# A change to a kernel

A Trainium2 kernel in raw Bass. Each change is traced through the code before it is run; then its result is given, and at the end why.

## The inputs

From the reference program:

~~~python
D_MODEL = 1024
BATCH = 1
SEQ = 1024
DEPTH = 1
HEAD_DIM = 64
Q_BLOCK = 128
CONV_WIDTH = 3
CONV_CH = 256
DSA_HEADS = 4
IDX_HEADS = 4
IDX_DIM = 64
DSA_TOPK_MAX = 256
FOX_HEADS = 4
SWA_HEADS = 4
SWA_KV_HEADS = 2
WINDOW = 128
N_BRANCH = 4
BRANCH_WIDTH = 256
D_FF = -(-8 * D_MODEL // (3 * 256)) * 256
RMS_EPS = 1e-6
N_MOD = 6
IN_SIZES = (
    CONV_CH, CONV_CH, CONV_CH,
    DSA_HEADS * HEAD_DIM, HEAD_DIM, HEAD_DIM,
    IDX_HEADS * IDX_DIM, IDX_DIM, IDX_HEADS,
    FOX_HEADS * HEAD_DIM, FOX_HEADS * HEAD_DIM, FOX_HEADS * HEAD_DIM, FOX_HEADS,
    SWA_HEADS * HEAD_DIM, SWA_KV_HEADS * HEAD_DIM, SWA_KV_HEADS * HEAD_DIM,
    N_BRANCH * D_MODEL,
)
IN_WIDTH = sum(IN_SIZES)
kernel_name = "hybrid_gated_parallel_mixers"
_drawn_inputs = setup_inputs
def setup_inputs(seed: int = 0) -> dict:
    key = jax.random.key(seed)
    ks = jax.random.split(key, 16)
    nrm = lambda k, shape, s: jax.random.normal(k, shape, jnp.float32) * s
    return {
        "x": nrm(ks[0], (BATCH, SEQ, D_MODEL), 1.0),
        "c": nrm(ks[1], (BATCH, D_MODEL), 1.0),
        "w_ada": nrm(ks[2], (DEPTH, D_MODEL, N_MOD * D_MODEL), 0.5 * D_MODEL ** -0.5),
        "b_ada": nrm(ks[3], (DEPTH, N_MOD * D_MODEL), 0.02),
        "norm_g": 1.0 + nrm(ks[4], (DEPTH, 4, D_MODEL), 0.05),
        "w_in": nrm(ks[5], (DEPTH, D_MODEL, IN_WIDTH), D_MODEL ** -0.5),
        "conv_w": nrm(ks[6], (DEPTH, CONV_WIDTH, CONV_CH), CONV_WIDTH ** -0.5),
        "fox_bias": 2.0 + nrm(ks[7], (DEPTH, FOX_HEADS), 0.5),
        "swa_sinks": nrm(ks[8], (DEPTH, SWA_HEADS), 0.5),
        "w_branch": nrm(ks[9], (DEPTH, N_BRANCH, BRANCH_WIDTH, D_MODEL), BRANCH_WIDTH ** -0.5),
        "w_o": nrm(ks[10], (DEPTH, D_MODEL, D_MODEL), D_MODEL ** -0.5),
        "w_gate": nrm(ks[11], (DEPTH, D_MODEL, D_FF), D_MODEL ** -0.5),
        "w_up": nrm(ks[12], (DEPTH, D_MODEL, D_FF), D_MODEL ** -0.5),
        "w_down": nrm(ks[13], (DEPTH, D_FF, D_MODEL), D_FF ** -0.5),
    }
def setup_inputs(seed=0):
    import zlib
    import numpy as np
    out = dict(_drawn_inputs(seed))
    spreads = {}
    factors = {'fox_bias': 2.905, 'swa_sinks': 8.0}
    for name, (base, spread) in spreads.items():
        noise = np.random.default_rng([zlib.crc32(name.encode()), seed]).standard_normal(out[name].shape)
        drawn = base * np.exp(spread * noise) if base else spread * noise
        out[name] = __import__('jax').numpy.asarray(drawn.astype(out[name].dtype))
    for name, factor in factors.items():
        out[name] = (out[name] * factor).astype(out[name].dtype)
    return out
~~~

## The kernel

This version passes the check below. Parts that the changes do not touch are left out, as marked.

~~~python
from contextlib import ExitStack, contextmanager
import concourse.bass as bass
from concourse import mybir
F32 = mybir.dt.float32
F32R = mybir.dt.float32r
BF16 = mybir.dt.bfloat16
ALU = mybir.AluOpType
ACT = mybir.ActivationFunctionType
P = 128
D = 1024
L = 1024
KT = D // P
TT = L // P
HALF = 512
HD = 64
HEADS = 4
BW = 256
BT = BW // P
FF = -(-8 * D // (3 * 256)) * 256
FT = FF // P
FG = FT // 2
# ... lines 22 to 29 left out
VN = 456
T_IDX, T_CONV, T_FOX, T_SWA, T_AFS = 0, 3, 9, 13, 16
T_DSA = T_AFS + 3 * KT
T_GD = T_DSA + 2
# ... lines 34 to 41 stand in the diff
FFN_FIRST = (0, 1, 3, 5, 2, 4)
ADA_LATE = [(chunk, k) for k in range(KT) for chunk in (2, 3, 4)] + [(2, KT)] + [(5, k) for k in range(KT + 1)]
# ... lines 44 to 48 left out
class Order:
    def __init__(self, eng, sem):
        self.eng, self.sem, self.base, self.k = eng, sem, 0, 0
    def mark(self, ins):
        ins.then_inc(self.sem, 1)
        self.k += 1
    def wait(self):
        self.eng.wait_ge(self.sem, self.base + self.k)
    def then_wait(self, ins):
        self.mark(ins)
        self.wait()
    @contextmanager
    def loop(self, n, per):
        start = self.base + self.k
        with self.eng.Fori(0, n) as i:
            self.base, self.k = start + i * per, 0
            yield i
            assert self.k == per, (self.k, per)
        self.base, self.k = start + n * per, 0
def build(nc, x, w_z, w_v, w_gates, w_o, w_ffn, w_ada, cols, rows, per_head, consts, window_bias, distance, out):
    with ExitStack() as ctx:
        def sb(name, shape, dt=F32):
            return ctx.enter_context(nc.sbuf_tensor(name, shape, dt))
# ... lines 72 to 84 stand in the diff
        col_pack = sb("col_pack", [P, 62])
# ... lines 86 to 102 left out
        lf = sb("lf", [P, 3, TT * HEADS])
# ... lines 104 to 114 stand in the diff
        conv_w = col_pack[:, 56:62].rearrange("p (c k) -> p c k", c=2)
        fox_b, sinks = head_pack[:, 0:4], head_pack[:, 4:8]
        h_hi, h_lo = h_t[:, 0], h_t[:, 1]
# ... lines 118 to 124 left out
        sc_at, at = {}, TT * VN
# ... lines 126 to 132 left out
        x1 = region_b[:, :].rearrange("p (t n) -> p t n", t=8)
# ... lines 134 to 140 left out
        act2 = [sig, prj]
        def y_hi(buf):
            return y_t[:, buf, 0]
        def y_lo(buf):
            return y_t[:, buf, 1]
# ... lines 146 to 162 left out
        fox_keys = [(stacks[T_FOX + 2 + i][1], (stacks[T_FOX + 2 + i][2][0], odd_lo[:, :])) for i in range(2)]
# ... lines 164 to 169 stand in the diff
        s_pack = sem("s_pack")
# ... lines 171 to 174 left out
        s_raw = [sem("s_raw0"), sem("s_raw1")]
        s_rawv = [sem("s_rawv0"), sem("s_rawv1")]
        s_w_hi = sem("s_w_hi")
        s_w_lo = sem("s_w_lo")
# ... lines 179 to 189 left out
        s_h = sem("s_h")
        s_v = sem("s_v")
        s_vn = sem("s_vn")
        s_z = sem("s_z")
# ... lines 194 to 218 left out
        s_t = sem("s_t")
# ... lines 220 to 237 left out
        s_x1 = sem("s_x1")
        s_silu2 = sem("s_silu2")
# ... lines 240 to 245 stand in the diff
        s_yroot = sem("s_yroot")
# ... lines 247 to 251 left out
        fox_units = [("fox", b, 2 * pair + j) for pair in range(2) for b in reversed(range(TT)) for j in range(2)]
# ... lines 253 to 255 left out
        def group_of(u):
            kind, b, h = units[u]
# ... lines 258 to 303 left out
        def _(sp):
# ... lines 305 to 312 left out
            def tile_load(T, src, i=0, step=0):
                if T >= 2:
                    sp.wait_ge(s_w_lo, T - 1 + i * step)
                sp.dma_start(raw[:, T % 2, 0:src.shape[-1]], src).then_inc(s_raw[T % 2], 16)
# ... lines 317 to 357 left out
            sp.wait_ge(s_spill, 16 * KT)
            for dt in range(KT):
                sp.dma_start(z[:, dt], mix_dram[:, dt, :]).then_inc(s_refill, 16)
            for row in range(2):
                sp.dma_start(g_row[row], rows[2 + row:3 + row, :].partition_broadcast(P)).then_inc(s_rows, 16)
            for k in range(KT):
# ... lines 364 to 366 left out
                tile_load(T, w_gates[3 * KT + T - T_GD] if T < T_WO else w_o[T - T_WO])
            for T in range(T_WO + 2, T_FFN):
                tile_load(T, w_o[T - T_WO])
            sp.wait_ge(s_mod, 4)
            sp.wait_ge(s_g_row, 2)
# ... lines 372 to 391 stand in the diff
                    c = slice(half * HALF, (half + 1) * HALF)
                    mm = product(o, w_t[:, slot, 0, w], w_t[:, slot, 1, w], m_hi[:, k, c], m_lo[:, k, c],
                                 k == 0, k == n - 1)
                    if read is not None:
                        mm.then_inc(read, 1)
                    if between is not None:
                        between(k)
                return mm
            def turn_x(t):
# ... lines 401 to 403 left out
                for k in range(KT):
                    mm = pe.transpose(ps[:, 2 * (t % 2) + k // 4, (k % 4) * P:(k % 4 + 1) * P],
# ... lines 406 to 671 left out
            pe.wait_ge(s_x1, 4)
# ... lines 673 to 675 left out
            pe.wait_ge(s_x1, 5)
# ... lines 677 to 679 left out
            pe.wait_ge(s_x1, 6)
# ... lines 681 to 683 left out
            second_values_read(3)
# ... lines 685 to 695 stand in the diff
                    pe.wait_ge(s_a if up else s_silu2, n - 1)
                if j >= 2:
                    hi, lo = wide_a[:, 2 * (j - 2)], wide_a[:, 2 * (j - 2) + 1]
                else:
                    hi, lo = w_t[:, (T_FFN + j) % 2, 0], w_t[:, (T_FFN + j) % 2, 1]
                c = slice(half * HALF, (half + 1) * HALF)
                for k in range(KT):
                    w = slice(k * P, (k + 1) * P)
# ... lines 704 to 728 stand in the diff
            first_half(0, 0)
            pe.wait_ge(s_x1, 8)
            norm_x1(7)
            pe.wait_ge(s_w_lo, T_FFN + 2)
            second_values_read(5)
            first_half(1, 0)
            for j in range(2, 4):
                pe.wait_ge(s_w_lo, T_FFN + j + 1)
                first_half(j, 0)
# ... lines 738 to 752 stand in the diff
            def split_hi(T, i=0, step=0, n=None):
                act.wait_ge(s_raw[T % 2], 16 * (T // 2 + 1) + i * (8 * step))
                if T >= 2:
                    act.wait_ge(s_z, 2 * (T - 1) + i * (2 * step))
                n = n or width(T)
                act.activation(w_t[:, T % 2, 0, 0:n], raw[:, T % 2, 0:n], ACT.Copy).then_inc(s_w_hi, 1)
            def z_half(T, half):
                if half == 0:
                    split_hi(T + 1)
                act.wait_ge(s_z, 2 * T + half + 1)
                if T in stacks:
                    c = slice(half * HALF, (half + 1) * HALF)
                    if T == T_FOX and half == 0:
                        act.wait_ge(s_conv, BT)
                    if T == T_FOX + 2 and half == 0:
                        act.wait_ge(s_key_out, 32)
                    for rows_, dst, _ in stack_parts(T):
                        ins = act.activation(dst[rows_, c], ps[rows_, half, :], ACT.Copy, scale=stack_scale(T))
# ... lines 771 to 791 left out
            def square_sum(src, col, squares):
                order.then_wait(act.activation(squares, src, ACT.Square, accum_out=stat[:, col:col + 1]))
            def banks(b):
                return ps[:, b:b + 2, :].rearrange("p a n -> p (a n)")
# ... lines 796 to 936 left out
            def first_split(j):
                T = T_FFN + j
# ... lines 939 to 945 stand in the diff
            def o_root(t):
                act.wait_ge(s_z, 2 * (T_WO + t + 1))
                square_sum(o_banks(t).rearrange("p a (b n) -> p a b n", b=2), TT + t, waste)
                roots(TT + t, TT + t + 1, s_oroot)
            def x1_root(t):
                act.wait_ge(s_x1, t + 1)
                square_sum(x1[:, t].rearrange("p (a b n) -> p a b n", a=2, b=2), 2 * TT + t, waste)
                roots(2 * TT + t, 2 * TT + t + 1, s_root)
            def h_values(t):
                act.wait_ge(s_ht, TT + t + 1)
                act.wait_ge(s_h, 2 * (TT + t))
                for kk in range(KT // 2, KT):
                    ins = act.activation(h_tmp[:, kk * P:(kk + 1) * P],
# ... lines 959 to 978 left out
            first_split(2)
# ... lines 980 to 1036 stand in the diff
            order = Order(pool, pool_order)
            pool.memset(eps[:, :], EPS).then_inc(s_mix, 1)
            def split_lo(T, i=0, step=0, n=None):
                n = n or width(T)
                pool.wait_ge(s_w_hi, T + 1 + i * step)
                pool.tensor_tensor(w_t[:, T % 2, 1, 0:n], raw[:, T % 2, 0:n],
                                   w_t[:, T % 2, 0, 0:n].bitcast(F32), ALU.subtract).then_inc(s_w_lo, 1)
            def h_lo_part(v):
                pool.wait_ge(s_h_hi, v + 1)
                t, kh = (v // 2) % TT, v % 2
                at = (slice(None), slice(4 * kh, 4 * kh + 4), slice(t * P, (t + 1) * P))
                pool.tensor_tensor(h_lo[at], h_tmp[:, kh * HALF:(kh + 1) * HALF].rearrange("p (k n) -> p k n", k=4),
                                   h_hi[at].bitcast(F32), ALU.subtract).then_inc(s_h, 1)
            part = vw_half[0]
# ... lines 1051 to 1136 left out
            def first_split_lo(j):
                T = T_FFN + j
# ... lines 1139 to 1148 stand in the diff
            for t in range(TT):
                h_lo_part(2 * (TT + t))
# ... lines 1151 to 1190 stand in the diff
        @block.vector
        def _(dve):
            order = Order(dve, dve_order)
            dve.wait_ge(s_pack, 48)
            dve.tensor_copy(ident_b[:, :], ident)
            order.mark(dve.tensor_copy(tri_b[:, :], tri))
            def ada(n, k, dst):
                dve.wait_ge(s_ada[n % 3], 16 * (n // 3 + 1))
                src, s = ada_raw[n % 3], silu_c[:, k:k + 1] if k < KT else 1.0 / P
                if k == 0:
                    ins = dve.tensor_scalar(dst, src, s, None, ALU.mult)
                else:
                    dve.wait_ge(s_ada_used, n - (2 if 2 * KT <= n < ADA_G1 else 0))
                    ins = dve.scalar_tensor_tensor(dst, src, s, dst, ALU.mult, ALU.add)
# ... lines 1205 to 1467 left out
            def second_norm(t):
                dve.wait_ge(s_root, TT + t + 1)
                c = 2 * TT + t
                order.then_wait(dve.reciprocal(rstd[:, c:c + 1], root[:, c:c + 1]))
# ... lines 1472 to 1477 left out
            for t, turned in ((3, (0,)), (4, (1, 2)), (5, (3,)), (6, (4,)), (7, (5,))):
                residual(t)
                for u in turned:
                    h_values(TT + u, 2)
# ... lines 1482 to 1511 stand in the diff
                ffn_group(i, False)
# ... lines 1513 to 1518 stand in the diff
    import numpy as np
# ... lines 1520 to 1539 left out
    at = [sum(sizes[:i]) for i in range(len(sizes))]
# ... lines 1541 to 1564 left out
        gate, up = ([tile(w, span(f * P)) for f in (2 * i, 2 * i + 1)] for w in (w_gate, w_up))
        ffn += [gate[0], up[0], down[0], gate[1], down[1], up[1]]
    w_ffn = np.stack(ffn)
# ... lines 1568 to 1590 left out
~~~

## The check

Each version is built for the chip and then run in the instruction-level simulator with its race detector on. The run must end, and the outputs must be finite and agree with the reference within bounds. A version can fail by a data race, a semaphore race, a deadlock, NaN or inf, wrong values, a read of memory that it has not written, or a refusal by the build. The simulator fills memory that was never written with NaN and refuses most reads of bytes that still belong to an earlier tile. The race detector takes semaphore waits and drains, with what follows from them, as order. Queue order serves between TensorE's matmuls and transposes, except in the row-tile case below; on another engine it does not order a compute instruction's write after an earlier compute instruction's read, whatever the distance. It also counts as data races, when nothing orders them, two engines on one PSUM bank and 32-partition quadrant, reads included; two matmuls from different row tiles of one tiling mode into one bank and quadrant; and two Pool instructions in which different Q7 cores both read or both write the same 16 partitions, the cores being counted from each operand's start partition. A wait on an engine's compute instruction covers its earlier compute instructions. Most reads of SBUF or PSUM bytes last written under another tensor's name are refused, padding included.

## Change 1, to the kernel above

~~~diff
--- before.py
+++ after.py
@@ -34,8 +34,11 @@
 T_WO = T_GD + KT
 T_FFN = T_WO + KT
 GT = (KT + BT) * P
-FFN_AT = (0, 1, 3, 5)
-FFN_AHEAD = ((1,), (2, 3), (4, 5), (6,))
+PIECES = (0, 3, 1, 5, 2, 4)
+SLOTS = 6
+OPERANDS, STEPS = 18, 14
+STEP_BANK = (0, 1, 2, 1, 3, 0, 3)
+STEP_NEW = (True, True, True, False, True, False, False)
 WO_BANK = (0, 2, 4, 6, 2, 0, 4, 6)
 NORM_BANK = (0, 4, 6, 2, 0, 2, 4, 6)
 WO_TOGETHER = 3
@@ -72,13 +75,17 @@
         def sem(name):
             return ctx.enter_context(nc.semaphore(name))
         h_t = sb("h_t", [P, 2, KT, L], F32R)
+        w_t_at = nc.sbuf_base
+        h_t_at = w_t_at - 2 * KT * L * 4
         w_t = sb("w_t", [P, 2, 2, GT], F32R)
         y_t_at = nc.sbuf_base
         y_t = sb("y_t", [P, 2, 2, BT, L], F32R)
         raw = sb("raw", [P, 2, GT])
         region_a_at = nc.sbuf_base
         region_a = sb("region_a", [P, 8 * L])
+        region_b_at = nc.sbuf_base
         region_b = sb("region_b", [P, 8 * L])
+        region_c_at = nc.sbuf_base
         region_c = sb("region_c", [P, 2 * L])
         region_d_at = nc.sbuf_base
         region_d = sb("region_d", [P, L])
@@ -104,11 +111,17 @@
         stack_a = nc.alloc_sbuf_tensor_at("stack_a", [P, 4, L], F32R, offset=region_a_at)
         odd_lo = nc.alloc_sbuf_tensor_at("odd_lo", [P, L], F32R, offset=region_d_at)
         wide_a = nc.alloc_sbuf_tensor_at("wide_a", [P, 8, L], F32R, offset=region_a_at)
+        wide_b = nc.alloc_sbuf_tensor_at("wide_b", [P, 4, 4, HALF], F32R, offset=region_b_at)
+        slot_c = nc.alloc_sbuf_tensor_at("slot_c", [P, L], F32R, offset=region_c_at)
+        h_f = nc.alloc_sbuf_tensor_at("h_f", [P, 2, KT, L], F32, offset=h_t_at)
+        w_f = nc.alloc_sbuf_tensor_at("w_f", [P, 4 * GT], F32, offset=w_t_at)
+        y_f = nc.alloc_sbuf_tensor_at("y_f", [P, 2, 2, BT, L], F32, offset=y_t_at)
         ya_back = nc.alloc_sbuf_tensor_at("ya_back", [P, BT, L], F32, offset=y_t_at + BT * L * 4)
         ps = ctx.enter_context(nc.psum_tensor("ps", [P, 8, HALF], F32))
         ya_dram = nc.dram_tensor("ya_dram", (P, BT, L), F32, kind="Internal").ap()
         key_dram = nc.dram_tensor("key_dram", (HD, 2, L), F32, kind="Internal").ap()
         mix_dram = nc.dram_tensor("mix_dram", (P, KT, L), F32, kind="Internal").ap()
+        x1_dram = nc.dram_tensor("x1_dram", (P, TT, D), F32, kind="Internal").ap()
         ident, tri, upper, ones, minus = (const[:, i, :] for i in range(5))
         c_col, g0_col, g2_col = col_pack[:, 0:8], col_pack[:, 8:16], col_pack[:, 16:24]
         bias_col = [col_pack[:, 24 + 8 * i:32 + 8 * i] for i in range(4)]
@@ -164,6 +177,39 @@
         stack_order = sorted(stacks)
         wo_at = [(ys[2 * k], ys[2 * k + 1]) for k in range(4)] + [(wide_a[:, 2 * k], wide_a[:, 2 * k + 1]) for k in range(4)]
         waste = w_t[:, :, :, D:GT]
+        w_flat = w_t[:, :, :, :].rearrange("p a b n -> p (a b n)")
+        slot_of = [w_flat[:, n * L:(n + 1) * L] for n in range(SLOTS - 1)] + [slot_c[:, :]]
+        slot_hi, slot_lo = [s[:, 0:HALF] for s in slot_of], [s[:, HALF:L] for s in slot_of]
+        slot_f = [w_f[:, n * L + HALF:(n + 1) * L] for n in range(SLOTS - 1)] + [region_c[:, HALF:L]]
+        raw_at = [raw[:, 0, 0:D], raw[:, 1, 0:D], region_d[:, :]]
+        def h_block(kh, half):
+            at = (slice(None), slice(4 * kh, 4 * kh + 4), slice(half * HALF, (half + 1) * HALF))
+            return (h_hi[at], h_lo[at]), (h_f[:, 0][at], h_f[:, 1][at])
+        (b11, b11_f), (b12, b12_f), (b21, b21_f), (b22, b22_f) = (h_block(kh, half) for kh in (0, 1) for half in (0, 1))
+        wide_f = region_b[:, :].rearrange("p (a c n) -> p a c n", a=4, c=4)
+        t1, t2 = (wide_b[:, 0], wide_b[:, 1]), (wide_b[:, 2], wide_b[:, 3])
+        t1_f, t2_f = (wide_f[:, 0], wide_f[:, 1]), (wide_f[:, 2], wide_f[:, 3])
+        t3, t3_f = b12, b12_f
+        t4, t4_f = (tuple(y[:, 1, a].rearrange("p b (c n) -> p (b c) n", c=2) for a in range(2)) for y in (y_t, y_f))
+        step_moving = (b11, t2, t4, t3, t1, b21, b22)
+        act_hi, act_lo = y_f[:, 0, 0], y_f[:, 0, 1]
+        def quarter(a, f, half):
+            return a[:, f, half * HALF:(half + 1) * HALF]
+        LATE = ((1, 0), (1, 1), (0, 0), (0, 1))
+        PAIR = ((0, 1), (2, 0))
+        def operand(n):
+            if n >= 14:
+                return raw_at[1 + (n - 14) % 2][:, (n - 14) // 2 * HALF:(n - 14) // 2 * HALF + HALF]
+            g, s = n // 7, n % 7
+            a, b = PAIR[g]
+            if s == 1:
+                return slot_f[n % SLOTS]
+            src = raw_at[b if s in (2, 4) else a]
+            return src[:, HALF:L] if s in (2, 5, 6) else src[:, 0:HALF]
+        def count(i, per, k, ahead=0):
+            return i * per + (per * (ahead - 1) + k)
+        def made(i, n, ahead=0):
+            return count(i, OPERANDS, 4 + n + 1, ahead)
         rows_of = [slice(0, HD), slice(HD, P)]
         def lo_halves(T):
             return 2 * sum(t < T for t in stack_order)
@@ -240,6 +286,25 @@
         s_a = sem("s_a")
         s_a_hi = sem("s_a_hi")
         s_a_lo = sem("s_a_lo")
+        s_x1_out = sem("s_x1_out")
+        s_x1_in = [sem("s_x1_in0"), sem("s_x1_in1")]
+        s_piece = [sem(f"s_piece{n}") for n in range(3)]
+        s_slot_hi = sem("s_slot_hi")
+        s_slot_lo = sem("s_slot_lo")
+        s_combined = sem("s_combined")
+        s_step = sem("s_step")
+        s_first = sem("s_first")
+        s_u = sem("s_u")
+        s_silu3 = sem("s_silu3")
+        s_act = sem("s_act")
+        s_act_hi = sem("s_act_hi")
+        s_act_lo = sem("s_act_lo")
+        s_t1_sum = sem("s_t1_sum")
+        s_t2_sum = sem("s_t2_sum")
+        s_t3_sum = [sem("s_t3_sum_dve"), sem("s_t3_sum_pool")]
+        s_t4_sum = sem("s_t4_sum")
+        s_t_hi = {n: sem(f"s_t{n}_hi") for n in (1, 2, 3, 4)}
+        s_t_lo = {n: sem(f"s_t{n}_lo") for n in (1, 2, 3, 4)}
         s_y = sem("s_y")
         s_yf = sem("s_yf")
         s_zero = sem("s_zero")
@@ -372,20 +437,49 @@
             for t in range(TT):
                 sp.dma_start(x1[:, t], x[t * P:(t + 1) * P, :]).then_inc(s_xt[t], 16)
             for j, m in enumerate(FFN_FIRST):
+                if j == 4:
+                    for t in range(TT):
+                        sp.wait_ge(s_x1, t + 1)
+                        sp.dma_start(x1_dram[:, t, :], x1[:, t]).then_inc(s_x1_out, 16)
                 tile_load(T_FFN + j, w_ffn[m])
-            with sp.Fori(1, FG) as i:
-                for j in range(6):
-                    tile_load(T_FFN + j, w_ffn[i * 6 + j], i, 6)
+            def piece_load(i, p, ahead=0):
+                m = PIECES[p] + 6 * ahead
+                sp.dma_start(raw_at[p % 3], w_ffn[i * 6 + m]).then_inc(s_piece[p % 3], 16)
+            sp.wait_ge(s_slot_lo, 4)
+            piece_load(1, 0)
+            piece_load(1, 1)
+            sp.wait_ge(s_a_lo, 4)
+            piece_load(1, 2)
+            def group_pieces(i, last):
+                sp.wait_ge(s_slot_lo, made(i, 6))
+                piece_load(i, 3)
+                piece_load(i, 4)
+                sp.wait_ge(s_slot_lo, made(i, 13))
+                piece_load(i, 5)
+                if last:
+                    return
+                piece_load(i, 0, 1)
+                sp.wait_ge(s_slot_lo, made(i, 16))
+                piece_load(i, 1, 1)
+                sp.wait_ge(s_slot_lo, made(i, 17))
+                piece_load(i, 2, 1)
+            with sp.Fori(1, FG - 1) as i:
+                group_pieces(i, False)
+            group_pieces(FG - 1, True)
+            for j, step in ((1, 9), (0, 12)):
+                sp.wait_ge(s_step, count(FG - 1, STEPS, step))
+                for t in range(4 * j, 4 * j + 4):
+                    sp.dma_start(x1[:, t], x1_dram[:, t, :]).then_inc(s_x1_in[j], 16)
             for t in range(TT):
                 sp.wait_ge(s_final, t + 1)
                 sp.dma_start(out[t * P:(t + 1) * P, :], x1[:, t]).then_inc(s_out, 16)
             sp.wait_ge(s_out, 16 * TT)
         @block.tensor
         def _(pe):
-            def product(o, a_hi, a_lo, m_hi, m_lo, first, last):
-                pe.matmul(o, a_hi, m_hi, start=first, stop=False)
-                pe.matmul(o, a_hi, m_lo, start=False, stop=False)
-                return pe.matmul(o, a_lo, m_hi, start=False, stop=last)
+            def product(o, a_hi, a_lo, m_hi, m_lo, first, last, more=False):
+                pe.matmul(o, a_hi, m_hi, start=first, stop=False, skip_group_check=more)
+                pe.matmul(o, a_hi, m_lo, start=False, stop=False, skip_group_check=more)
+                return pe.matmul(o, a_lo, m_hi, start=False, stop=last, skip_group_check=more)
             def tile_half(o, slot, half, k0=0, n=KT, m_hi=h_hi, m_lo=h_lo, read=None, between=None):
                 for k in range(n):
                     w = slice((k0 + k) * P, (k0 + k + 1) * P)
@@ -685,11 +779,6 @@
             norm_x1(5)
             pe.wait_ge(s_x1, 7)
             norm_x1(6)
-            def ffn_half(i, j, half):
-                f, up = j // 2, j % 2
-                if f:
-                    pe.wait_ge(s_a if up else s_silu2, i * 4 + (half + 1))
-                tile_half(ps[:, 2 * up + half, :], (T_FFN + j) % 2, half).then_inc(s_z, 1)
             def first_half(j, half):
                 up, n = j % 2, 2 * half + j // 2
                 if half:
@@ -704,25 +793,60 @@
                     mm = product(ps[:, 2 * up + n % 2, :], hi[:, w], lo[:, w], h_hi[:, k, c], h_lo[:, k, c],
                                  k == 0, k == KT - 1)
                 mm.then_inc(s_z, 1)
-            def ffn_weights(i, j):
-                pe.wait_ge(s_w_lo, i * 6 + (T_FFN + FFN_AT[j] + 1))
-            def ffn_down(i, first=False):
+            def down_product(bank, t, c):
+                tok = slice(t * P, (t + 1) * P)
+                for f in range(2):
+                    n = (14 + 2 * c + f) % SLOTS
+                    mm = product(ps[:, bank, :], y_t[:, 0, 0, f, tok], y_t[:, 0, 1, f, tok], slot_hi[n], slot_lo[n],
+                                 f == 0, f == 1)
+                mm.then_inc(s_y, 1)
+            def first_down():
                 for q in range(2 * TT):
-                    t, c = q // 2, q % 2
+                    c, t = q // TT, q % TT
+                    if t == 0:
+                        pe.wait_ge(s_a_lo, 2)
+                        pe.wait_ge(s_slot_lo, 2 + 2 * c)
+                    if t == TT // 2:
+                        pe.wait_ge(s_a_lo, 4)
+                    if q >= 4:
+                        pe.wait_ge(s_yf, q - 3)
+                    down_product(4 + q % 4, t, c)
+            def step(i, g, s):
+                n = 7 * g + s
+                pe.wait_ge(s_slot_lo, made(i, n))
+                if g == 0 and STEP_NEW[s]:
+                    pe.wait_ge(s_yf, count(i, 2 * TT, 2 * TT + STEP_BANK[s] - 3))
+                if s == 3:
+                    pe.wait_ge(s_u, count(i, 10, 5 * g + 1))
+                if s == 5:
+                    pe.wait_ge(s_first, count(i, 2, g + 1))
+                if s == 6:
+                    pe.wait_ge(s_u, count(i, 10, 5 * g + 4))
+                if s in (1, 2, 3, 4):
+                    T = (2, 4, 3, 1)[s - 1]
+                    pe.wait_ge(s_t_lo[T], 2 if T == 3 else 1)
+                m_hi, m_lo = step_moving[s]
+                hi, lo, new = slot_hi[n % SLOTS], slot_lo[n % SLOTS], STEP_NEW[s]
+                for k in range(KT // 2):
+                    w = slice(k * P, (k + 1) * P)
+                    mm = product(ps[:, 4 * g + STEP_BANK[s], :], hi[:, w], lo[:, w], m_hi[:, k], m_lo[:, k],
+                                 new and k == 0, k == KT // 2 - 1, not new)
+                mm.then_inc(s_step, 1)
+            def ffn_group(i, last):
+                for g in range(2):
+                    for s in range(7):
+                        step(i, g, s)
+                for q in range(2 * TT):
+                    c, t = (q % 2, q // 2) if last else (q // TT, q % TT)
                     if q == 0:
-                        pe.wait_ge(s_a_lo, 2 if first else i * 4 + 3)
-                    if q == TT:
-                        pe.wait_ge(s_a_lo, 4 if first else i * 4 + 4)
-                    if not first:
+                        pe.wait_ge(s_act_lo, count(i, 4, 3))
+                    if t == TT // 2:
+                        pe.wait_ge(s_act_lo, count(i, 4, 4))
+                    if (q < 2 if last else t == 0):
+                        pe.wait_ge(s_slot_lo, made(i, 15 + 2 * c))
+                    if q >= 4:
                         pe.wait_ge(s_yf, i * 16 + (q - 3))
-                    elif q >= 4:
-                        pe.wait_ge(s_yf, q - 3)
-                    for f in range(2):
-                        tok = slice(t * P, (t + 1) * P)
-                        cc = slice(c * HALF, (c + 1) * HALF)
-                        mm = product(ps[:, 4 + q % 4, :], y_t[:, 0, 0, f, tok], y_t[:, 0, 1, f, tok],
-                                     y_t[:, 1, 0, f, cc], y_t[:, 1, 1, f, cc], f == 0, f == 1)
-                    mm.then_inc(s_y, 1)
+                    down_product(q % 4, t, c)
             pe.wait_ge(s_w_lo, T_FFN + 1)
             second_values_read(4)
             pe.wait_ge(s_h, 3 * TT)
@@ -738,15 +862,11 @@
             pe.wait_ge(s_h, 4 * TT)
             for j in range(4):
                 first_half(j, 1)
-            pe.wait_ge(s_w_lo, T_FFN + 6)
             second_values_read(7)
-            ffn_down(0, True)
-            with pe.Fori(1, FG) as i:
-                for j in range(4):
-                    ffn_weights(i, j)
-                    for half in range(2):
-                        ffn_half(i, j, half)
-                ffn_down(i)
+            first_down()
+            with pe.Fori(1, FG - 1) as i:
+                ffn_group(i, False)
+            ffn_group(FG - 1, True)
         @block.scalar
         def _(act):
             order = Order(act, act_order)
@@ -939,7 +1059,7 @@
                 act.wait_ge(s_raw[T % 2], 16 * (T // 2 + 1))
                 if j >= 2:
                     act.wait_ge(s_z, 2 * T_FFN)
-                dst = w_t[:, T % 2, 0, 0:D] if j < 2 else wide_a[:, 2 * (j - 2)] if j < 4 else y_hi(1)[:, j - 4, :]
+                dst = w_t[:, T % 2, 0, 0:D] if j < 2 else wide_a[:, 2 * (j - 2)]
                 act.activation(dst, raw[:, T % 2, 0:D], ACT.Copy).then_inc(s_w_hi, 1)
             first_split(0)
             first_split(1)
@@ -980,57 +1100,113 @@
             second_h(6)
             first_split(3)
             second_h(7)
+            def slot_free(i, n, ahead=0):
+                if isinstance(i, int) and i + ahead == 1 and n < 2:
+                    act.wait_ge(s_z, 2 * T_FFN + 6)
+                elif n < 2:
+                    act.wait_ge(s_step, count(i, STEPS, STEPS - 1 + n, ahead - 1))
+                elif n < 4:
+                    act.wait_ge(s_y, count(i, 2 * TT, 2 * TT + TT, ahead - 1))
+                elif n < SLOTS:
+                    act.wait_ge(s_y, count(i, 2 * TT, 2 * TT + 2 * TT, ahead - 1))
+                else:
+                    act.wait_ge(s_step, count(i, STEPS, n - SLOTS + 1, ahead))
+            def slot_split(i, n, ahead=0):
+                slot_free(i, n, ahead)
+                if n in (0, 2):
+                    act.wait_ge(s_piece[n // 2], count(i, 32, 16, ahead))
+                if n in (7, 9):
+                    act.wait_ge(s_piece[2 if n == 7 else 0], count(i, 32, 16 if n == 7 else 32, ahead))
+                if n in (14, 15):
+                    act.wait_ge(s_piece[n - 13], count(i, 32, 32, ahead))
+                if n < 14 and n % 7 in (1, 3, 4, 6):
+                    act.wait_ge(s_combined, count(i, 10, n // 7 * 5 + {1: 2, 3: 1, 4: 3, 6: 5}[n % 7], ahead))
+                act.activation(slot_hi[n % SLOTS], operand(n), ACT.Copy).then_inc(s_slot_hi, 1)
+            def first_term(i, g):
+                act.wait_ge(s_step, count(i, STEPS, 7 * g + 1))
+                act.activation(quarter(act_lo if g else act_hi, 1, 0), ps[:, 4 * g, :], ACT.Copy).then_inc(s_first, 1)
+            def silu(i, v):
+                f, half = LATE[v]
+                at = quarter(act_hi, f, half)
+                if (f, half) == (0, 0):
+                    act.wait_ge(s_step, count(i, STEPS, 6))
+                    act.activation(at, ps[:, 0, :], ACT.Silu).then_inc(s_silu3, 1)
+                else:
+                    act.wait_ge(s_u, count(i, 10, {0: 3, 1: 4, 3: 5}[v]))
+                    act.activation(at, at, ACT.Silu).then_inc(s_silu3, 1)
+            def a_hi(i, v):
+                act.wait_ge(s_act, count(i, 4, v + 1))
+                act.activation(quarter(y_hi(0), *LATE[v]), quarter(act_lo, *LATE[v]), ACT.Copy).then_inc(s_act_hi, 1)
             def ffn_group(i, last):
-                def split(m):
-                    T = T_FFN + m
-                    act.wait_ge(s_raw[T % 2], 16 * (T // 2 + 1) + i * 48)
-                    if m in (2, 4):
-                        dst = y_hi(1)[:, m // 2 - 1, :]
-                    else:
-                        j = {0: 0, 1: 1, 3: 2, 5: 3, 6: 4}[m]
-                        act.wait_ge(s_z, i * 8 + (2 * (T_FFN + j) - 2))
-                        dst = w_t[:, (T_FFN + j) % 2, 0, 0:D]
-                    act.activation(dst, raw[:, T % 2, 0:D], ACT.Copy).then_inc(s_w_hi, 1)
-                for j in range(4):
-                    for m in FFN_AHEAD[j]:
-                        if m < 6 or not last:
-                            split(m)
-                    f, up = j // 2, j % 2
-                    for half in range(2):
-                        n = 2 * f + half
-                        c = slice(half * HALF, (half + 1) * HALF)
-                        if up:
-                            act.wait_ge(s_a, i * 4 + (n + 1))
-                            act.activation(y_hi(0)[:, f, c], act2[half], ACT.Copy).then_inc(s_a_hi, 1)
-                        else:
-                            act.wait_ge(s_z, i * 8 + (2 * (T_FFN + j) + half + 1))
-                            if n == 0:
-                                act.wait_ge(s_h, 4 * TT)
-                            if f:
-                                act.wait_ge(s_a_lo, i * 4 + (half + 1))
-                            act.activation(act2[half], ps[:, half, :], ACT.Silu).then_inc(s_silu2, 1)
-            for n in range(4):
+                first_term(i, 0)
+                for n in (6, 7, 8, 9):
+                    slot_split(i, n)
+                silu(i, 0)
+                slot_split(i, 10)
+                silu(i, 1)
+                silu(i, 2)
+                slot_split(i, 11)
+                slot_split(i, 12)
+                silu(i, 3)
+                first_term(i, 1)
+                for n in (13, 14, 15, 16):
+                    slot_split(i, n)
+                a_hi(i, 0)
+                slot_split(i, 17)
+                a_hi(i, 1)
+                if not last:
+                    slot_split(i, 0, 1)
+                a_hi(i, 2)
+                a_hi(i, 3)
+                if not last:
+                    for n in range(1, SLOTS):
+                        slot_split(i, n, 1)
+            def first_silu(n):
                 act.wait_ge(s_z, 2 * T_FFN + 2 * n + 1)
                 if n == 0:
                     act.wait_ge(s_h, 4 * TT)
                 if n >= 2:
                     act.wait_ge(s_a_lo, n - 1)
                 act.activation(act2[n % 2], ps[:, n % 2, :], ACT.Silu).then_inc(s_silu2, 1)
-                if n < 2:
-                    first_split(4 + n)
-                if n == 3:
-                    T = T_FFN + 6
-                    act.wait_ge(s_raw[T % 2], 16 * (T // 2 + 1))
-                    act.activation(w_t[:, T % 2, 0, 0:D], raw[:, T % 2, 0:D], ACT.Copy).then_inc(s_w_hi, 1)
+            def first_a_hi(n):
                 act.wait_ge(s_a, n + 1)
                 act.activation(y_hi(0)[:, n % 2, n // 2 * HALF:(n // 2 + 1) * HALF], act2[n % 2],
                                ACT.Copy).then_inc(s_a_hi, 1)
+            def first_down_split(n):
+                c, f = (n - 14) // 2, n % 2
+                T = T_FFN + 4 + f
+                act.wait_ge(s_raw[T % 2], 16 * (T // 2 + 1))
+                act.wait_ge(s_z, 2 * T_FFN + 6)
+                if n == 17:
+                    act.wait_ge(s_x1, TT)
+                act.activation(slot_hi[n % SLOTS], raw[:, T % 2, c * HALF:(c + 1) * HALF], ACT.Copy) \
+                   .then_inc(s_slot_hi, 1)
+            def t_hi(T, s, k=slice(0, 4)):
+                act.wait_ge(s, 1)
+                hi, lo = {1: t1, 2: t2, 3: t3, 4: t4}[T][0], {1: t1_f, 2: t2_f, 3: t3_f, 4: t4_f}[T][1]
+                act.activation(hi[:, k], lo[:, k], ACT.Copy).then_inc(s_t_hi[T], 1)
+            for n in range(3):
+                first_silu(n)
+                first_a_hi(n)
+            for n in range(14, 18):
+                first_down_split(n)
+            t_hi(2, s_t2_sum)
+            first_silu(3)
+            t_hi(1, s_t1_sum)
+            first_a_hi(3)
+            t_hi(4, s_t4_sum)
+            slot_split(1, 0)
+            t_hi(3, s_t3_sum[0], slice(0, 2))
+            slot_split(1, 1)
+            t_hi(3, s_t3_sum[1], slice(2, 4))
+            for n in range(2, SLOTS):
+                slot_split(1, n)
             with act.Fori(1, FG - 1) as i:
                 ffn_group(i, False)
             ffn_group(FG - 1, True)
             for t in range(TT):
                 act.wait_ge(s_yf, 16 * (FG - 1) + 2 * (t + 1))
-                square_sum(z[:, t], t, banks(0))
+                square_sum(z[:, t], t, banks(4))
                 roots(t, t + 1, s_yroot)
         @block.gpsimd
         def _(pool):
@@ -1139,10 +1315,8 @@
                 pool.wait_ge(s_w_hi, T + 1)
                 if j < 2:
                     hi, lo = w_t[:, T % 2, 0, 0:D], w_t[:, T % 2, 1, 0:D]
-                elif j < 4:
+                else:
                     hi, lo = wide_a[:, 2 * (j - 2)], wide_a[:, 2 * (j - 2) + 1]
-                else:
-                    hi, lo = y_hi(1)[:, j - 4, :], y_lo(1)[:, j - 4, :]
                 pool.tensor_tensor(lo, raw[:, T % 2, 0:D], hi.bitcast(F32), ALU.subtract).then_inc(s_w_lo, 1)
             first_split_lo(0)
             first_split_lo(1)
@@ -1151,40 +1325,101 @@
                 h_lo_part(2 * (TT + t) + 1)
                 if t in (5, 6):
                     first_split_lo(t - 3)
-            for n in range(4):
-                if n < 2:
-                    first_split_lo(4 + n)
+            def slot_free(i, n, ahead=0):
+                if isinstance(i, int) and i + ahead == 1 and n < 2:
+                    pool.wait_ge(s_z, 2 * T_FFN + 6)
+                elif n < 2:
+                    pool.wait_ge(s_step, count(i, STEPS, STEPS - 1 + n, ahead - 1))
+                elif n < 4:
+                    pool.wait_ge(s_y, count(i, 2 * TT, 2 * TT + TT, ahead - 1))
+                elif n < SLOTS:
+                    pool.wait_ge(s_y, count(i, 2 * TT, 2 * TT + 2 * TT, ahead - 1))
+                else:
+                    pool.wait_ge(s_step, count(i, STEPS, n - SLOTS + 1, ahead))
+            def slot_rest(i, n, ahead=0):
+                pool.wait_ge(s_slot_hi, made(i, n, ahead))
+                pool.tensor_tensor(slot_lo[n % SLOTS], operand(n), slot_hi[n % SLOTS].bitcast(F32),
+                                   ALU.subtract).then_inc(s_slot_lo, 1)
+            def combine(i, g, k, ahead=0):
+                a, b = (raw_at[p] for p in PAIR[g])
+                low, high = slice(0, HALF), slice(HALF, L)
+                n0 = 7 * g
+                if k == 1:
+                    pool.wait_ge(s_slot_lo, made(i, n0, ahead))
+                    pool.wait_ge(s_piece[PAIR[g][1]], count(i, 32, 32 if g else 16, ahead))
+                    ins = pool.tensor_tensor(a[:, low], a[:, low], b[:, low], ALU.subtract)
+                elif k == 2:
+                    slot_free(i, n0 + 1, ahead)
+                    pool.wait_ge(s_combined, count(i, 10, 5 * g + 1, ahead))
+                    ins = pool.tensor_tensor(slot_f[(n0 + 1) % SLOTS], b[:, high], a[:, low], ALU.subtract)
+                elif k == 3:
+                    pool.wait_ge(s_combined, count(i, 10, 5 * g + 1, ahead))
+                    ins = pool.tensor_tensor(b[:, low], b[:, low], b[:, high], ALU.add)
+                elif k == 4:
+                    pool.wait_ge(s_slot_lo, made(i, n0 + 5, ahead))
+                    ins = pool.tensor_tensor(a[:, high], a[:, high], b[:, high], ALU.subtract)
+                else:
+                    pool.wait_ge(s_combined, count(i, 10, 5 * g + 4, ahead))
+                    ins = pool.tensor_tensor(a[:, high], a[:, high], a[:, low], ALU.add)
+                ins.then_inc(s_combined, 1)
+            def next_operands(i, ahead, upto=SLOTS):
+                slot_rest(i, 0, ahead)
+                for k in (1, 2, 3):
+                    combine(i, 0, k, ahead)
+                for n in range(1, SLOTS):
+                    slot_rest(i, n, ahead)
+                for k in (4, 5):
+                    combine(i, 0, k, ahead)
+            def ffn_group(i, last):
+                slot_rest(i, 6)
+                slot_rest(i, 7)
+                for k in (1, 2, 3):
+                    combine(i, 1, k)
+                for n in range(8, 13):
+                    slot_rest(i, n)
+                for k in (4, 5):
+                    combine(i, 1, k)
+                for n in range(13, OPERANDS):
+                    slot_rest(i, n)
+                if not last:
+                    next_operands(i, 1)
+            def first_a_lo(n):
                 c = slice(n // 2 * HALF, (n // 2 + 1) * HALF)
                 pool.wait_ge(s_a_hi, n + 1)
                 pool.tensor_tensor(y_lo(0)[:, n % 2, c], act2[n % 2], y_hi(0)[:, n % 2, c].bitcast(F32),
                                    ALU.subtract).then_inc(s_a_lo, 1)
-            T = T_FFN + 6
-            pool.wait_ge(s_w_hi, T + 1)
-            pool.tensor_tensor(w_t[:, T % 2, 1, 0:D], raw[:, T % 2, 0:D], w_t[:, T % 2, 0, 0:D].bitcast(F32),
-                               ALU.subtract).then_inc(s_w_lo, 1)
-            def ffn_group(i, last):
-                def split(m):
-                    T = T_FFN + m
-                    pool.wait_ge(s_w_hi, i * 6 + (T + 1))
-                    if m in (2, 4):
-                        hi, lo = y_hi(1)[:, m // 2 - 1, :], y_lo(1)[:, m // 2 - 1, :]
-                    else:
-                        slot = (T_FFN + {0: 0, 1: 1, 3: 2, 5: 3, 6: 4}[m]) % 2
-                        hi, lo = w_t[:, slot, 0, 0:D], w_t[:, slot, 1, 0:D]
-                    pool.tensor_tensor(lo, raw[:, T % 2, 0:D], hi.bitcast(F32), ALU.subtract).then_inc(s_w_lo, 1)
-                for j in range(4):
-                    for m in FFN_AHEAD[j]:
-                        if m < 6 or not last:
-                            split(m)
-                    for half in range(2) if j in (1, 3) else ():
-                        f = j // 2
-                        c = slice(half * HALF, (half + 1) * HALF)
-                        pool.wait_ge(s_a_hi, i * 4 + (2 * f + half + 1))
-                        pool.tensor_tensor(y_lo(0)[:, f, c], act2[half], y_hi(0)[:, f, c].bitcast(F32),
-                                           ALU.subtract).then_inc(s_a_lo, 1)
+            for n in range(3):
+                first_a_lo(n)
+            for n in range(14, 18):
+                c, f = (n - 14) // 2, n % 2
+                pool.wait_ge(s_slot_hi, n - 13)
+                pool.tensor_tensor(slot_lo[n % SLOTS], raw[:, (T_FFN + 4 + f) % 2, c * HALF:(c + 1) * HALF],
+                                   slot_hi[n % SLOTS].bitcast(F32), ALU.subtract).then_inc(s_slot_lo, 1)
+            pool.wait_ge(s_t2_sum, 1)
+            pool.wait_ge(s_t_hi[1], 1)
+            pool.tensor_tensor(t1[1], t1_f[1], t1_f[0], ALU.subtract).then_inc(s_t_lo[1], 1)
+            first_a_lo(3)
+            k = slice(2, 4)
+            pool.wait_ge(s_z, 2 * T_FFN + 8)
+            for a in range(2):
+                order.mark(pool.tensor_tensor(t3_f[a][:, k], b22_f[a][:, k], b12_f[a][:, k], ALU.subtract))
+            order.wait()
+            pool.tensor_tensor(t3_f[1][:, k], t3_f[1][:, k], t3_f[0][:, k], ALU.add).then_inc(s_t3_sum[1], 1)
+            slot_rest(1, 0)
+            for n in (1, 2, 3):
+                combine(1, 0, n)
+            slot_rest(1, 1)
+            pool.wait_ge(s_t_hi[3], 2)
+            pool.tensor_tensor(t3[1][:, k], t3_f[1][:, k], t3_f[0][:, k], ALU.subtract).then_inc(s_t_lo[3], 1)
+            for n in range(2, SLOTS):
+                slot_rest(1, n)
+            for n in (4, 5):
+                combine(1, 0, n)
             with pool.Fori(1, FG - 1) as i:
                 ffn_group(i, False)
             ffn_group(FG - 1, True)
+            for j in range(2):
+                pool.wait_ge(s_x1_in[j], 64)
             for t in range(TT - 1):
                 pool.wait_ge(s_y_norm, t + 1)
                 pool.tensor_tensor(x1[:, t], x1[:, t], z[:, t], ALU.add).then_inc(s_final, 1)
@@ -1482,30 +1717,135 @@
                 second_norm(t)
             h_values(TT + 6, 2)
             h_values(TT + 7, 2)
-            for n in range(4):
+            def first_product(n):
                 dve.wait_ge(s_silu2, n + 1)
                 dve.wait_ge(s_z, 2 * T_FFN + 2 * n + 2)
                 dve.tensor_tensor(act2[n % 2], ps[:, 2 + n % 2, :], act2[n % 2], ALU.mult).then_inc(s_a, 1)
+            two = [slice(0, 2), slice(2, 4)]
+            def part(pair, k):
+                return pair[0][:, k], pair[1][:, k]
+            def t1_sum():
+                dve.wait_ge(s_h, 4 * TT)
+                dve.wait_ge(s_x1_out, 16 * TT)
+                for k in two:
+                    (o_hi, o_lo), (p_hi, p_lo), (q_hi, q_lo) = (part(a, k) for a in (t1_f, b12_f, b11_f))
+                    dve.tensor_tensor(o_lo, p_hi, q_hi, ALU.subtract)
+                    order.then_wait(dve.tensor_tensor(o_hi, p_lo, q_lo, ALU.subtract))
+                    ins = dve.tensor_tensor(o_lo, o_lo, o_hi, ALU.add)
+                    if k is two[0]:
+                        order.mark(ins)
+                ins.then_inc(s_t1_sum, 1)
+                order.wait()
+                dve.wait_ge(s_t1_sum, 1)
+            def t2_sum():
+                for k in two:
+                    (_, o_lo), (p_hi, p_lo), (_, q_lo) = (part(a, k) for a in (t2_f, b22_f, t1_f))
+                    order.then_wait(dve.tensor_tensor(o_lo, p_hi, q_lo, ALU.subtract))
+                    ins = dve.tensor_tensor(o_lo, o_lo, p_lo, ALU.add)
+                    if k is two[0]:
+                        order.mark(ins)
+                ins.then_inc(s_t2_sum, 1)
+                order.wait()
+                dve.wait_ge(s_t2_sum, 1)
+            def t4_sum():
+                for k in two:
+                    (_, o_lo), (p_hi, p_lo), (_, q_lo) = (part(a, k) for a in (t4_f, b21_f, t2_f))
+                    order.then_wait(dve.tensor_tensor(o_lo, p_hi, q_lo, ALU.subtract))
+                    ins = dve.tensor_tensor(o_lo, o_lo, p_lo, ALU.add)
+                    if k is two[0]:
+                        order.mark(ins)
+                ins.then_inc(s_t4_sum, 1)
+            def t_rest(T, n, k=slice(0, 4)):
+                dve.wait_ge(s_t_hi[T], n)
+                lo, (hi_f, lo_f) = {2: t2, 3: t3, 4: t4}[T][1], {2: t2_f, 3: t3_f, 4: t4_f}[T]
+                dve.tensor_tensor(lo[:, k], lo_f[:, k], hi_f[:, k], ALU.subtract) \
+                   .then_inc(s_t_lo[T], 1)
+            def first_out(q):
+                c, t = q // TT, q % TT
+                dve.wait_ge(s_y, q + 1)
+                dve.tensor_copy(z[:, t, c * HALF:(c + 1) * HALF], ps[:, 4 + q % 4, :]).then_inc(s_yf, 1)
+            first_product(0)
+            t1_sum()
+            first_product(1)
+            t2_sum()
+            first_product(2)
+            t4_sum()
+            dve.wait_ge(s_t4_sum, 1)
+            t_rest(2, 1)
+            first_product(3)
+            dve.wait_ge(s_z, 2 * T_FFN + 8)
+            (o_hi, o_lo), (p_hi, p_lo) = (part(a, two[0]) for a in (t3_f, b22_f))
+            dve.tensor_tensor(o_hi, p_hi, o_hi, ALU.subtract)
+            order.then_wait(dve.tensor_tensor(o_lo, p_lo, o_lo, ALU.subtract))
+            dve.tensor_tensor(o_lo, o_lo, o_hi, ALU.add).then_inc(s_t3_sum[0], 1)
             for q in range(2 * TT):
-                dve.wait_ge(s_y, q + 1)
-                dve.tensor_copy(z[:, q // 2, q % 2 * HALF:(q % 2 + 1) * HALF], ps[:, 4 + q % 4, :]).then_inc(s_yf, 1)
+                first_out(q)
+                if q == 2:
+                    t_rest(4, 1)
+                if q == 6:
+                    t_rest(3, 1, two[0])
             def y_norm(t):
                 dve.wait_ge(s_yroot, t + 1)
                 order.then_wait(dve.reciprocal(rstd[:, t:t + 1], root[:, t:t + 1]))
                 dve.scalar_tensor_tensor(z[:, t], z[:, t], rstd[:, t:t + 1], g_row[1], ALU.mult, ALU.mult) \
                    .then_inc(s_y_norm, 1)
+            def sums(i, g, s):
+                base, o = 5 * g, act_lo if g else act_hi
+                first, upper, both, other = (quarter(o, f, half) for f, half in ((1, 0), (0, 1), (1, 1), (1, 0)))
+                def ready(k):
+                    dve.wait_ge(s_step, count(i, STEPS, 7 * g + k))
+                def done(k):
+                    dve.wait_ge(s_u, count(i, 10, base + k))
+                def add(dst, src, bank):
+                    dve.tensor_tensor(dst, ps[:, 4 * g + bank, :], src, ALU.add).then_inc(s_u, 1)
+                ready(s)
+                if s == 2:
+                    dve.wait_ge(s_first, count(i, 2, g + 1))
+                    add(upper, first, 1)
+                elif s == 4:
+                    add(both, first, 1)
+                    done(2)
+                    add(other, both, 2)
+                elif s == 5:
+                    done(3)
+                    add(both, both, 3)
+                else:
+                    done(1)
+                    add(upper, upper, 3)
+            def product(i, v):
+                f, half = LATE[v]
+                at = quarter(act_lo, f, half)
+                dve.wait_ge(s_silu3, count(i, 4, v + 1))
+                if v == 2:
+                    dve.wait_ge(s_step, count(i, STEPS, 13))
+                    src = ps[:, 4, :]
+                else:
+                    dve.wait_ge(s_u, count(i, 10, 5 + {0: 3, 1: 4, 3: 5}[v]))
+                    src = at
+                dve.tensor_tensor(at, src, quarter(act_hi, f, half), ALU.mult).then_inc(s_act, 1)
+            def a_rest(i, v):
+                dve.wait_ge(s_act_hi, count(i, 4, v + 1))
+                dve.tensor_tensor(quarter(y_lo(0), *LATE[v]), quarter(act_lo, *LATE[v]), quarter(act_hi, *LATE[v]),
+                                  ALU.subtract).then_inc(s_act_lo, 1)
             def ffn_group(i, last):
-                for f in range(2):
-                    for half in range(2):
-                        n = 2 * f + half
-                        dve.wait_ge(s_silu2, i * 4 + (n + 1))
-                        dve.wait_ge(s_z, i * 8 + (2 * (T_FFN + 2 * f + 1) + half + 1))
-                        dve.tensor_tensor(act2[half], ps[:, 2 + half, :], act2[half], ALU.mult).then_inc(s_a, 1)
+                for s in (2, 4, 5, 7):
+                    sums(i, 0, s)
+                sums(i, 1, 2)
+                sums(i, 1, 4)
+                product(i, 0)
+                sums(i, 1, 5)
+                product(i, 1)
+                product(i, 2)
+                for v in range(3):
+                    a_rest(i, v)
+                sums(i, 1, 7)
+                product(i, 3)
+                a_rest(i, 3)
                 for q in range(2 * TT):
-                    t, c = q // 2, q % 2
+                    c, t = (q % 2, q // 2) if last else (q // TT, q % TT)
                     dst = z[:, t, c * HALF:(c + 1) * HALF]
                     dve.wait_ge(s_y, i * 16 + (q + 1))
-                    dve.tensor_tensor(dst, ps[:, 4 + q % 4, :], dst, ALU.add).then_inc(s_yf, 1)
+                    dve.tensor_tensor(dst, ps[:, q % 4, :], dst, ALU.add).then_inc(s_yf, 1)
                     if last and c and t >= 1:
                         y_norm(t - 1)
             with dve.Fori(1, FG - 1) as i:
@@ -1513,6 +1853,7 @@
             ffn_group(FG - 1, True)
             y_norm(TT - 1)
             dve.wait_ge(s_y_norm, TT)
+            dve.wait_ge(s_x1_in[1], 64)
             dve.wait_ge(s_final, TT - 1)
             dve.tensor_tensor(x1[:, TT - 1], x1[:, TT - 1], z[:, TT - 1], ALU.add).then_inc(s_final, 1)
 def _host():
~~~

### Trace

1. Hunks in diff order.
   - Constants: `PIECES`, `SLOTS=6`, 18 operands and 14 steps per group, with `STEP_BANK`.
   - Allocation: aliases `wide_b` (region_b), `slot_c` (region_c), `h_f` over `h_t`, `w_f` over `w_t`, `y_f` over `y_t`, plus `x1_dram`.
   - Views: six weight slots, three raw buffers, `b11` to `b22`, `t1` to `t4`, `operand`, `count`, `made`.
   - Semaphores: `s_piece`, `s_slot_hi/lo`, `s_combined`, `s_step`, `s_u` and the `s_t*` set.
   - SP: x1 spill, piece loads, x1 refill.
   - PE: seven-product steps per 2x2 block, down products into banks q%4.
   - ACT: splits, SiLU, `t_hi`. Pool: rests and combinations. DVE: T sums, U sums, products, rests, outputs.

2. Is the algebra right? With a low/high = A11/A12 and b low/high = A21/A22, `combine` makes A11-A21, then A22 minus that, then A21+A22, then A12-A22, then A12-A22+A11-A21. The moving side is T1=B12-B11, T2=B22-T1, T3=B22-B12, T4=B21-T2. Bank 1 gives P6, then P6+P7. Bank 2 gives A22·T4, with its sign folded in. Bank 3 gives P5, then P5+P3. Bank 0 gives P1, then P1+P2. `sums` forms P1+P6, P1+P6+P7, C21, C22 and finally C12. All four results are Winograd's, so wrong values do not come from here.

3. Slots. 5 x 1024 floats equal 4 x GT = 5120, so slots 0 to 4 fill `w_t` exactly. `made(1,0)=5` follows the four first down splits. `made(1,17)=22` and `made(2,0)=23`, so the counts join. For group i+1, slot 0 waits for step 14(i-1)+13, whose operand 12 used slot 0. Slot 1 waits for one more. Slots 2 and 3 wait for s_y 16i+8, and slots 4 and 5 for 16i+16. Operand 6 waits for step 1 of its group and operand 17 for step 12 (operand 11, slot 5). For group 1, slots 0 and 1 wait for `2 * T_FFN + 6`, by which both halves of j=0 and j=1 are done. Slots 2 to 5 of that group wait for s_y 8 and 16. Reuse is covered.

4. Pieces. gate0, gate1 and up0 go to raw 0, 1, 2, then up1, down0 and down1 to raw 0, 1, 2. Operand 6 is the last reader of gate0; `made(i, 6)` precedes up1 and down0. Operand 13 finishes up0 and up1; `made(i, 13)` precedes down1 and the next gate0. Operands 16 and 17 finish down0 and down1, before the next gate1 and up0. Per group each `s_piece` rises by 32. Each earlier wait is met before the next load on its semaphore is issued, so no partial DMA counts mix. The Trainium skill's DMA page warns of exactly that when two transfers share a semaphore.

5. PSUM. In group i, bank b of g=0 waits for s_yf 16i+b-3, the read of q=12+b in the group before. For i=1 this reaches 16 at bank 3, which also frees banks 4 to 7 from `first_out` before g=1. Step 3 waits for `s_u` 1 before accumulating into bank 1. Step 5 waits for the copied P1, and step 6 for `s_u` 4. Down products begin after `s_act_lo` 3, by which DVE has finished g=0 and ACT has read bank 0. The final squares use banks 4 and 5, while the last outputs use 0 to 3. No bank conflict appears.

6. DVE in-place sums. `both` is written by s_u 2, read after `done(2)`, then updated after `done(3)`. `upper` is updated after `done(1)`. These waits order same-engine reads and writes.

7. Does the start-up chain deadlock? SP loads j=4 after all of `s_x1` and queues the x1 spill first. `t1_sum` waits for `s_x1_out` 128 and ACT's `t_hi` calls follow in producer order. DVE's fourth product waits for `s_silu2` 4; ACT gets there after `t_hi(2)`, whose sum DVE has already issued. `t_rest(4)` comes after q=2 and needs ACT past `first_a_hi(3)`, which needs the fourth product, already done. `t_rest(3)` at q=6 needs ACT past `slot_split(1, 0)`. That split needs piece 0, issued after four `s_slot_lo`. No cycle is seen.

8. Refill. Region_b's upper half (t=4..7) is T2, last read at step 9. The lower half is T1, last read at step 12. SP waits for exactly 9 and 12 of the last group.

9. Who wrote the bytes, under which name? `slot_f[1]` is written by Pool under `w_f` and read under `w_f` by ACT and Pool, which is sound. `t_hi` reads the low part of each sum, written under the same F32 name by DVE (and Pool for T3). That is sound too.

10. What about `b12_f` and `b11_f`? They come from `h_f[:, 0]` and `h_f[:, 1]`. Those bytes are written as `h_hi` and `h_lo`, views of `h_t`; `h_lo_part` writes `h_lo[at]` and reads the high half through `h_hi[at].bitcast(F32)`, keeping the name. No printed line writes `h_f` before `t1_sum`. Its first computation is `dve.tensor_tensor(o_lo, p_hi, q_hi, ALU.subtract)` with `p_hi` and `q_hi` from `h_f`. It follows `s_h` 4*TT, so the bytes are last written under `h_t`. The check refuses most reads of bytes last written under another tensor's name. Is there a write or copy under `h_f` that closes this? The only printed ones are the T3 sums, later and on b12 alone. It stays open and is met on every schedule.

11. The pattern recurs. Pool's T1 remainder reads `t1_f[0]` (region_b) after ACT wrote `t1[0]` under `wide_b`. `t_rest` reads `hi_f` after a write through `wide_b`, `y_t` or `h_t`. `a_rest` reads `quarter(act_hi, ...)` under `y_f` right after ACT wrote `y_hi(0)` under `y_t`. In each case the order and values are right, but the name is not the writer's.

12. Weighing. Algebra, slot counts, banks and the start-up chain close on printed waits. The cross-name reads do not, and the earliest, in `t1_sum`, does not depend on timing. The forecast is a refused read there; the remaining doubt is whether same-sized aliases of one live buffer are truly treated as foreign.

Verdict before the run: it reads memory that it has not written, or goes out of bounds (chance of passing: 36 in 100).

### Result

The version read memory that it had not written, or went out of bounds.

~~~text
RuntimeError: Attempt to read data for sbuf tensor h_f_54 (id: 38) accessed memory that's potentially conflicting with
  - h_t (line 74, 
~~~

## Trying a fix

Step 10 found it: `h_f` (`h_f_54`, id 38) is the reader and `h_t` (line 74, message then cut) the writer, as in `t1_sum`. Rounded parts need bitcasts of their writer's tensor. Step 11's other reads, T3's remainders and its first DVE inputs are mended too.

~~~diff
--- before.py
+++ after.py
@@ -185,10 +185,10 @@
         def h_block(kh, half):
             at = (slice(None), slice(4 * kh, 4 * kh + 4), slice(half * HALF, (half + 1) * HALF))
-            return (h_hi[at], h_lo[at]), (h_f[:, 0][at], h_f[:, 1][at])
+            return (h_hi[at], h_lo[at]), tuple(h[at].bitcast(F32) for h in (h_hi, h_lo))
         (b11, b11_f), (b12, b12_f), (b21, b21_f), (b22, b22_f) = (h_block(kh, half) for kh in (0, 1) for half in (0, 1))
         wide_f = region_b[:, :].rearrange("p (a c n) -> p a c n", a=4, c=4)
         t1, t2 = (wide_b[:, 0], wide_b[:, 1]), (wide_b[:, 2], wide_b[:, 3])
         t1_f, t2_f = (wide_f[:, 0], wide_f[:, 1]), (wide_f[:, 2], wide_f[:, 3])
-        t3, t3_f = b12, b12_f
+        t3, t3_f = b12, tuple(h_f[:, a, 0:4, HALF:L] for a in range(2))
         t4, t4_f = (tuple(y[:, 1, a].rearrange("p b (c n) -> p (b c) n", c=2) for a in range(2)) for y in (y_t, y_f))
         step_moving = (b11, t2, t4, t3, t1, b21, b22)
@@ -1398,5 +1398,5 @@
             pool.wait_ge(s_t2_sum, 1)
             pool.wait_ge(s_t_hi[1], 1)
-            pool.tensor_tensor(t1[1], t1_f[1], t1_f[0], ALU.subtract).then_inc(s_t_lo[1], 1)
+            pool.tensor_tensor(t1[1], t1_f[1], t1[0].bitcast(F32), ALU.subtract).then_inc(s_t_lo[1], 1)
             first_a_lo(3)
             k = slice(2, 4)
@@ -1411,5 +1411,5 @@
             slot_rest(1, 1)
             pool.wait_ge(s_t_hi[3], 2)
-            pool.tensor_tensor(t3[1][:, k], t3_f[1][:, k], t3_f[0][:, k], ALU.subtract).then_inc(s_t_lo[3], 1)
+            pool.tensor_tensor(t3[1][:, k], t3_f[1][:, k], t3[0][:, k].bitcast(F32), ALU.subtract).then_inc(s_t_lo[3], 1)
             for n in range(2, SLOTS):
                 slot_rest(1, n)
@@ -1758,6 +1758,6 @@
             def t_rest(T, n, k=slice(0, 4)):
                 dve.wait_ge(s_t_hi[T], n)
-                lo, (hi_f, lo_f) = {2: t2, 3: t3, 4: t4}[T][1], {2: t2_f, 3: t3_f, 4: t4_f}[T]
-                dve.tensor_tensor(lo[:, k], lo_f[:, k], hi_f[:, k], ALU.subtract) \
+                (hi, lo), lo_f = {2: t2, 3: t3, 4: t4}[T], {2: t2_f, 3: t3_f, 4: t4_f}[T][1]
+                dve.tensor_tensor(lo[:, k], lo_f[:, k], hi[:, k].bitcast(F32), ALU.subtract) \
                    .then_inc(s_t_lo[T], 1)
             def first_out(q):
@@ -1775,7 +1775,7 @@
             first_product(3)
             dve.wait_ge(s_z, 2 * T_FFN + 8)
-            (o_hi, o_lo), (p_hi, p_lo) = (part(a, two[0]) for a in (t3_f, b22_f))
-            dve.tensor_tensor(o_hi, p_hi, o_hi, ALU.subtract)
-            order.then_wait(dve.tensor_tensor(o_lo, p_lo, o_lo, ALU.subtract))
+            (o_hi, o_lo), (p_hi, p_lo), (q_hi, q_lo) = (part(a, two[0]) for a in (t3_f, b22_f, b12_f))
+            dve.tensor_tensor(o_hi, p_hi, q_hi, ALU.subtract)
+            order.then_wait(dve.tensor_tensor(o_lo, p_lo, q_lo, ALU.subtract))
             dve.tensor_tensor(o_lo, o_lo, o_hi, ALU.add).then_inc(s_t3_sum[0], 1)
             for q in range(2 * TT):
@@ -1826,6 +1826,6 @@
             def a_rest(i, v):
                 dve.wait_ge(s_act_hi, count(i, 4, v + 1))
-                dve.tensor_tensor(quarter(y_lo(0), *LATE[v]), quarter(act_lo, *LATE[v]), quarter(act_hi, *LATE[v]),
-                                  ALU.subtract).then_inc(s_act_lo, 1)
+                dve.tensor_tensor(quarter(y_lo(0), *LATE[v]), quarter(act_lo, *LATE[v]),
+                                  quarter(y_hi(0), *LATE[v]).bitcast(F32), ALU.subtract).then_inc(s_act_lo, 1)
             def ffn_group(i, last):
                 for s in (2, 4, 5, 7):
~~~

Every printed read of a rounded part now goes through its writer's tensor, while unrounded sums keep their F32 names from write to read. Addresses, waits and counts stay the same, so no new order or space is needed. The remaining risk is a race that the first read hid, since the refused read came before the rest of the seven-product code; that keeps the chance well below certainty. Chance of passing: 77 in 100.

The patched version passed the check.

The run confirms that the name was what the check refused, and that the check finds nothing more once the reads that the patch renames are mended; the patched version was not run on a chip. The patch quiets the check: the program reads the same bytes after the same waits. It gives up no overlap and no part of the change. As the hunks were tested together, none but `h_block`'s bitcasts, whose read of `h_f` was the one refused, is proven needed alone.

## Why change 1 failed

The rule that decides it is the check's: a read counts by the name under which its bytes were last written, whatever the order. Before the change the printed remainders kept that name by reading a bitcast of the writer's own tensor, such as `hi.bitcast(F32)` or `h_hi[at].bitcast(F32)`. By the code, a chip would read the same bytes after the same waits, so only the checker objects (not run).

The trace in hindsight. The forecast was right, and step 10 decided it. One remark in step 7 is false: ACT's `t_hi` calls do not follow in producer order. DVE issues the sums as T1, T2, T4, T3, while ACT calls `t_hi(2, s_t2_sum)` before `t_hi(1, s_t1_sum)`. This does no harm, because neither of those two sums waits for a `t_hi`, and the finding of no cycle stands. Step 1's banks q%4 hold for `ffn_group` only: `first_down` uses `4 + q % 4`, as step 5 takes it. Recounting confirms 4 x 1280 = 5120 floats for five slots, `made(1,17)` = 22 and `made(2,0)` = 23, s_yf 16i+b-3, and T2 and T1 last read at steps 9 and 12. The result settles the doubt left in step 12: an alias of the same size over a live buffer does count as foreign. The patched version has none of step 11's mismatches; whether each would have been refused by itself is not run.

To carry over. When a change lays a second tensor over a buffer in use, such as an F32 alias over an F32R one, list for every read through either name which name last wrote those bytes. A `.bitcast(F32)` of the writer's own view keeps the name, while a separate tensor at the same offset does not.
